# A change to a kernel

A Trainium2 kernel in raw Bass for eight cores. Each change is traced through the code before it is run; then its result is given, and at the end why.

## The inputs

From the reference program:

~~~python
D_MODEL = 1024
BATCH = 32
SEQ = 256
DEPTH = 1
DEC_BATCH = 4
DEC_SEQ = 2048
PAST_LEN = 512
GRID_W = 64
N_HEADS = 8
HEAD_DIM = 64
D_ATT = N_HEADS * HEAD_DIM
N_POOL_GROUPS = 4
POOL_WINDOWS = (2, 4, 8, 16)
D_POOL = 512
POOL_GROUP_DIM = D_POOL // N_POOL_GROUPS
N_BRANCHES = 2
D_IN = D_POOL + 3 * D_ATT + N_BRANCHES * D_MODEL
D_FF = 2816
NA_KH = 8
NA_KW = 16
Q_BLOCK = 128
N_MOD = 9
EPS = 1e-6
NEG = -1e30
kernel_name = "hybrid_pool_natten_macaron_step"
def setup_inputs(seed: int = 0) -> dict:
    key = jax.random.key(seed)
    ks = jax.random.split(key, 32)
    f32 = jnp.float32
    def nrm(k, shape, scale=1.0):
        return jax.random.normal(k, shape, f32) * scale
    def gain(k, shape):
        return 1.0 + 0.1 * jax.random.normal(k, shape, f32)
    D = D_MODEL
    return {
        "x_prompt": nrm(ks[0], (BATCH, SEQ, D)),
        "x_sample": nrm(ks[1], (DEC_BATCH, DEC_SEQ, D)),
        "cache_k": nrm(ks[2], (DEC_BATCH, DEPTH, PAST_LEN, N_HEADS, HEAD_DIM)),
        "cache_v": nrm(ks[3], (DEC_BATCH, DEPTH, PAST_LEN, N_HEADS, HEAD_DIM)),
        "c": nrm(ks[4], (DEC_BATCH, D)),
        "c_ctx": nrm(ks[5], (D,)),
        "w_ada": nrm(ks[6], (DEPTH, D, N_MOD * D), D ** -0.5),
        "b_ada": nrm(ks[7], (DEPTH, N_MOD * D), 0.02),
        "g_ff1": gain(ks[8], (DEPTH, D)),
        "w_ff1_in": nrm(ks[9], (DEPTH, D, 2 * D_FF), D ** -0.5),
        "w_ff1_out": nrm(ks[10], (DEPTH, D_FF, D), D_FF ** -0.5),
        "g_mix": gain(ks[11], (DEPTH, D)),
        "w_in": nrm(ks[12], (DEPTH, D, D_IN), D ** -0.5),
        "q_gain": gain(ks[13], (DEPTH, HEAD_DIM)),
        "k_gain": gain(ks[14], (DEPTH, HEAD_DIM)),
        "w_pool": nrm(ks[15], (DEPTH, N_POOL_GROUPS, POOL_GROUP_DIM, POOL_GROUP_DIM), POOL_GROUP_DIM ** -0.5),
        "pool_scale": gain(ks[16], (DEPTH, D_POOL)),
        "rpb": nrm(ks[17], (DEPTH, N_HEADS, 2 * NA_KH - 1, 2 * NA_KW - 1), 0.1),
        "w_br_pool": nrm(ks[18], (DEPTH, D_POOL, D), D_POOL ** -0.5),
        "w_br_att": nrm(ks[19], (DEPTH, D_ATT, D), D_ATT ** -0.5),
        "w_out": nrm(ks[20], (DEPTH, D, D), D ** -0.5),
        "g_ff2": gain(ks[21], (DEPTH, D)),
        "w_ff2_in": nrm(ks[22], (DEPTH, D, 2 * D_FF), D ** -0.5),
        "w_ff2_out": nrm(ks[23], (DEPTH, D_FF, D), D_FF ** -0.5),
    }
~~~

## The kernel

This version passes the check below. Parts that the changes do not touch are left out, as marked.

~~~python
import contextlib
import numpy as np
import concourse.bass as bass
import concourse.mybir as mybir
from concourse.bass_utils import run_bass_kernel_spmd
F32 = mybir.dt.float32
BF16 = mybir.dt.bfloat16
AF = mybir.ActivationFunctionType
ALU = mybir.AluOpType
D = 1024
DFF = 2816
NJ = DFF // 128
NBLK = NJ // 2
# ... lines 14 to 17 left out
NOWN = NTOK_P + NTOK_S
# ... lines 19 to 26 left out
TT_ALL = [(0, 512, 0), (512, 512, 0), (1024, 512, 1), (1536, 512, 1), (2048, 256, 1)]
# ... lines 28 to 52 left out
def weight_units():
    units = []
    units += [("ada", u) for u in range(36)]
    for which in range(2):
# ... lines 57 to 60 left out
    units += [("wo", u) for u in range(4)]
# ... lines 62 to 65 left out
class Ring:
    def __init__(self, banks):
        self.banks = banks
        self.i = 0
    def next(self):
        b = self.banks[self.i % len(self.banks)]
        self.i += 1
        return b
class Norm:
    def __init__(self, i, stage, tile, sq, sc, mo, bufs=2):
        self.i = i
        self.stage = stage
        self.tile = tile
        self.sq = [sq[c % len(sq)] for c in range(8)]
        self.sc = [sc[c % len(sc)] for c in range(8)]
        self.mo = [mo[c % len(mo)] for c in range(8)]
# ... lines 82 to 88 stand in the diff
    alive = True
    for cost in main:
        m += cost
        while alive and s * total_main < m * total_side:
            try:
                s += next(side)
            except StopIteration:
                alive = False
    for _ in side:
        pass
def weave_gen(main, total_main, side, total_side):
    m = s = 0.0
    alive = True
    for cost in main:
        m += cost
        yield cost
        while alive and s * total_main < m * total_side:
            try:
                c = next(side)
            except StopIteration:
                alive = False
                break
            s += c
            yield c
    for c in side:
        yield c
def chain(*gens):
    for g in gens:
        for c in g:
            yield c
def run_all(gen):
    for _ in gen:
        pass
class Order:
# ... lines 123 to 126 left out
        self.bank = {}
# ... lines 128 to 134 left out
    def put(self, *step, bank=None):
        assert step not in self.nth, step
        self.nth[step] = self.kinds.get(step[0], 0)
        self.kinds[step[0]] = self.nth[step] + 1
        if bank is not None:
            self.bank[step] = bank
        self.steps.append(step)
    def after(self, *step):
        return self.nth[step] + 1
    def total(self, kind):
        return self.kinds[kind]
    def weight_sequence(self):
# ... lines 147 to 158 left out
        def wo(half):
# ... lines 160 to 173 left out
        for nm in ("q", "k", "p", "v"):
            win(0, nm)
        for nm in ("q", "k", "v"):
# ... lines 177 to 199 left out
    def give_back(self, *tag):
        self.free.append(self.slot[self.wpos[tag]])
        self.load()
def norm_order(o, nm, stat_banks, gap=0):
    i = nm.i
    for c in range(8):
        o.put("sq", i, c)
        yield 1
    for _ in range(gap):
        yield 1
    o.put("stat", i, bank=stat_banks.next())
    for _ in range(gap - 1):
        yield 1
    o.put("rstd", i)
    yield 1
    for c in range(8):
        o.put("sc", i, c)
        if gap:
            yield 1
            if c:
                o.put("mod", i, c - 1)
        else:
            o.put("mod", i, c)
            yield 1
# ... lines 224 to 229 stand in the diff
        o.give_back("ada", u)
def ff_order(o, which, tiles, rings, side):
    def pump(k):
        while k > 0 and side:
            try:
                next(side[0][1])
                k -= 1
            except StopIteration:
                side.pop(0)
    ntt = len(tiles)
    items = [(b, step) for b in range(NBLK) for step in range(ntt)]
    prev = None
    for cur in items + [None]:
        b, step = cur if cur else (NBLK, 0)
        first, last = which == 0 and b == 0, b >= NBLK - 1
        while side and side[0][0] <= step and not last:
# ... lines 246 to 249 left out
        def gate_up(jj):
# ... lines 251 to 253 left out
            o.put(*gu, bank=(rings["A"].next(), rings["A"].next()))
            if riders:
                o.put(*o.rider[gu], bank=rings["DN"].next())
                if jj == 1:
                    o.give_back("ada", riders[jj][0])
        if cur:
            gate_up(0)
            pump(3)
            if first and step + 1 < ntt:
                run_all(norm_order(o, NORMS[step + 1], rings["B"]))
            if first and step == 1:
                bank = rings["C"].next()
                ada_order(o, range(8, 12), bank)
                o.put("adaev", 8, 4, bank=bank)
                o.put("der", 2)
        for m in range(8):
# ... lines 270 to 272 left out
            if prev:
                o.put("dn", which, prev[0], tiles[prev[1]], m, bank=rings["DN"].next())
                if which == 1 and prev[0] == NBLK - 1:
                    o.put("out", tiles[prev[1]], m)
# ... lines 277 to 279 left out
            o.give_back("ffu", which, b)
        if prev and which == 0 and prev[0] == NBLK - 1:
# ... lines 282 to 288 stand in the diff
                o.put("mixconst")
            if which == 0 and prev[0] == 9:
                for i in range(3, 9):
                    o.put("der", i)
        prev = cur
    return side
def qk_order(o, half, nm, dense, stat):
    tiles = HALF_TILES[half] + ((4,) if half == 1 and nm == "k" else ())
    late = []
    for t in tiles:
        for hp in range(4):
            o.put("qk", half, nm, t, hp, bank=dense.next())
            late.append((half, nm, t, hp))
            if len(late) > 1:
                o.put("qkn", *late.pop(0), bank=stat.next())
            yield 2.0 * TT_ALL[t][1] / 512
    for u in range(2):
        o.give_back("win", half, nm, u)
    for x in late:
        o.put("qkn", *x, bank=stat.next())
def v_order(o, half, dense):
    o.put("vones", half)
    for i in range(NKV[half] // 128):
        o.put("v", half, i, bank=dense.next())
        yield 1.75
    for u in range(2):
        o.give_back("win", half, "v", u)
def pool_mix_order(o, half, g, dense):
    for ti in range(2):
        o.put("pmix", half, g, ti, bank=dense.next())
def p_order(o, half, dense, keep):
    late = []
    for g in range(4):
        if half == 0 and g == 0:
            o.put("ppad")
        if half == 1:
            o.put("phalo", g, bank=dense.next())
            yield 0.5
        for ti in range(2):
            o.put("p", half, g, ti, bank=dense.next())
            yield 1.75
        if g % 2 == 1:
            o.give_back("win", half, "p", g // 2)
        o.put("psum", half, g, 0)
        yield 0.25
        for x in late:
            pool_mix_order(o, half, x, dense)
        late = []
        for lvl in range(1, g + 1):
            o.put("psum", half, g, lvl)
            yield 0.25
        o.put("pedge", half, g)
        yield 0.25
        o.put("pdiff", half, g)
        yield 0.25
        if not keep:
            late.append(g)
    yield 0.25
    yield 0.25
    for x in late:
        pool_mix_order(o, half, x, dense)
# ... lines 350 to 396 left out
def merge_order(o, half, dense, jps):
    for jp in jps:
        for bb in range(2):
            for ti in range(2):
                for x in range(2):
                    o.put("gate", half, 2 * jp + bb, ti, x, bank=dense.next())
                    yield 1.75
                    o.put("br", half, 2 * jp + bb, ti, x, bank=dense.next())
                    yield 0.9
        for tag in ("g0", "br", "g1"):
            o.give_back(tag, half, jp)
def wo_order(o, half, dense):
    for ti in range(2):
        for m in range(8):
            o.put("wo", half, ti, m, bank=dense.next())
            yield 1.75
    for mu in range(4):
        o.give_back("wo", half, mu)
def make_order():
    o = Order()
    rings = {"A": Ring([0, 1, 2, 3]), "B": Ring([4, 5]), "C": Ring([6, 7]), "DN": Ring([4, 5, 6, 7])}
    o.put("xload", 0)
    o.load()
    for c in range(8):
        o.put("sq", 0, c)
    bank = rings["C"].next()
    ada_order(o, range(0, 4), bank)
    o.put("stat", 0, bank=rings["B"].next())
    ada_order(o, range(4, 8), bank)
    for t in (1, 2, 3, 4):
        o.put("xload", t)
    o.put("rstd", 0)
    for c in range(8):
        o.put("sc", 0, c)
    o.put("adaev", 0, 8, bank=bank)
    o.put("der", 0)
    o.put("der", 1)
# ... lines 434 to 444 stand in the diff
          ctx_order(o), 32.0)
    d3 = Ring([6, 7])
    weave(weave_gen(merge_order(o, 0, d3, range(4)), 64.0, p_order(o, 1, d3, True), 23.0), 108.0,
# ... lines 448 to 450 left out
    d4 = Ring([0, 1, 2, 3, 6, 7])
    for g in range(4):
        pool_mix_order(o, 1, g, d4)
    run_all(merge_order(o, 1, d4, [0]))
    run_all(wo_order(o, 0, d4))
    o.put("xreload", 2)
    o.put("xreload", 3)
    weave(merge_order(o, 1, d4, [1, 2, 3]), 64.0,
          chain(norm_order(o, NORMS[10], rings["B"], gap=4), norm_order(o, NORMS[11], rings["B"], gap=4)), 52.0)
    wg = wo_order(o, 1, d4)
    for _ in range(8):
        next(wg)
    weave(wg, 14.0, norm_order(o, NORMS[12], rings["B"], gap=4), 20.0)
    left = ff_order(o, 1, (0, 1, 2, 3), rings, [(3, norm_order(o, NORMS[13], rings["B"], gap=4))])
    assert not left and o.loaded == len(o.wseq)
# ... lines 466 to 470 left out
    def wait_ge(self, sem, value):
        if value > self.passed.get(sem.name, 0):
            self.passed[sem.name] = value
            self.e.wait_ge(sem, value)
# ... lines 475 to 493 left out
def build_program():
# ... lines 495 to 512 left out
    yo = dout("yoT", [128, 8, NOWN])
# ... lines 514 to 517 left out
    after, total, BANK = o.after, o.total, o.bank
    with es:
# ... lines 520 to 523 left out
        sig = {name: sem(name) for name in SIGNALS}
        ld_x = [sem("ld_x%d" % i) for i in range(10)]
        ld_w = [sem("ld_w%d" % i) for i in range(NSLOT)]
        spilled = [sem("spilled%d" % i) for i in range(4)]
# ... lines 528 to 531 left out
        def mem(off, nbytes, dtype, pattern=None, **dims):
            assert off % 4 == 0 and nbytes % 4 == 0 and off + nbytes <= NARENA * 4
            v = arena_t[:, off // 4:(off + nbytes) // 4]
            if dtype == BF16:
                v = v.bitcast(BF16)
            if pattern is not None:
                v = v.rearrange(pattern, **dims)
            return v
# ... lines 540 to 544 left out
        XT = [take(16384, F32, "p (c t) -> p c t", c=8) for _ in range(4)]
# ... lines 546 to 551 left out
        DER = take(576, F32, "p (i c k) -> p i c k", i=9, c=8)
# ... lines 553 to 566 left out
        oX = [0, 16384, 32768, 49152]
        oS = top[0]
        oYT = oS + 8192
        oRS = oYT + 8192
        oTB = oRS + 4096
        oF = oTB + 4096
        oXH = oF + 8192
        oG = oXH + 8256
        XH = mem(oXH, 8192, F32, "p (c t) -> p c t", c=8)
        RS = mem(oRS, 4096, F32, "p (s t) -> p s t", s=2)
# ... lines 577 to 591 stand in the diff
        KNF = mem(oG + 8192, 8192, F32, "p (s t) -> p s t", s=4)
        VST = mem(oG + 16384, 8192, F32, "p (s t) -> p s t", s=4)
        PRC = mem(oG + 24576, 4096, BF16, "p (s h t) -> p s h t", s=2, h=2)
        PRW = mem(oG, 10240, BF16, "p (s h t) -> p s h t", s=2, h=2)
# ... lines 596 to 625 stand in the diff
            if st[0] == "sq":
                name = "sq_" + NORMS[st[1]].sq[st[2]]
                SQ_AT[st[1:]] = (sig[name], cnt.add(name))
            elif st[0] == "sc":
                name = "sc_" + NORMS[st[1]].sc[st[2]]
                SC_AT[st[1:]] = (sig[name], cnt.add(name))
            elif st[0] == "mod":
                name = "xn_" + NORMS[st[1]].mo[st[2]]
                MOD_AT[st[1:]] = (sig[name], cnt.add(name))
            elif st[0] in ("psum", "pedge"):
                PS_AT[st] = cnt.add("ps")
            elif st[0] == "adaev":
# ... lines 638 to 640 left out
            elif st[0] == "adap":
# ... lines 642 to 648 left out
        def norm_of(stage, t):
            return 5 * stage + t
        def normed(q, i):
            for c in range(8):
                q.wait_ge(*MOD_AT[i, c])
# ... lines 654 to 661 left out
        def unit_done(tag):
# ... lines 663 to 670 left out
                return sig["dn"], after("dn", tag[1], tag[2], last_tile(tag[1]), 7)
# ... lines 672 to 683 left out
            return sig["wom"], after("wo", tag[1], 1, 2 * tag[2] + 1)
# ... lines 685 to 694 left out
        for n in range(16):
            sq, hp = ctx_at(n)
            ATT_AT[0, hp, sq // 2] = (sig["cat"], after("cturn", n))
# ... lines 698 to 700 left out
        def tile_ready(q, i, c):
            stage, t = NORMS[i].stage, NORMS[i].tile
            if stage == 0:
                q.wait_ge(ld_x[2 * t + c // 4], 16)
            elif stage == 1:
                q.wait_ge(sig["up"], after("gu", 0, NBLK - 1, t, 1))
                q.wait_ge(sig["y"], after("dn", 0, NBLK - 1, t, c))
            else:
# ... lines 709 to 717 stand in the diff
        @block.tensor
        def tensor_program(e):
            q = Queue(e)
# ... lines 721 to 725 left out
            def dense(b, w, cs, t, i, done, rider=None):
                n = TT_ALL[t][1]
                for kc in range(8):
                    q.wait_ge(*MOD_AT[i, kc])
                    mm = e.matmul(bank_ap(b)[:, 0:n], lhsT=w[:, kc, cs], rhs=xnview(kc, t),
                                  start=kc == 0, stop=kc == 7)
                    if rider:
                        _kind, u, bb = rider
                        if kc == 0:
                            take_bank(BANK[rider], sig["mod"], ADA_AT[u, bb])
                            unit_landed(q, ("ada", u))
                        am = e.matmul(bank_ap(BANK[rider])[:, 0:2],
# ... lines 738 to 742 left out
            def ada(u):
                group, units = next((g, n) for g, n in ADA_GROUPS if g <= u < g + n)
                b = BANK["ada", u]
                if u == group:
                    take_bank(b, sig["mod"], ADA_AT[u, 1])
# ... lines 748 to 756 left out
            def stat(i):
# ... lines 758 to 765 left out
                mm.then_inc(sig["stat"], 1)
# ... lines 767 to 777 left out
            def dn(which, b, t, m):
# ... lines 779 to 787 left out
                mm.then_inc(sig["dn"], 1)
# ... lines 789 to 803 left out
            def v(half, i):
# ... lines 805 to 810 left out
                for kc in range(8):
                    tag = ("win", half, "v", kc // 4)
                    unit_landed(q, tag)
                    q.wait_ge(*MOD_AT[norm_of(1, tk // 512), kc])
# ... lines 815 to 817 left out
            def phalo(g):
# ... lines 819 to 823 left out
                for kc in range(8):
                    q.wait_ge(*MOD_AT[norm_of(1, 4), kc])
# ... lines 826 to 844 left out
            def cs(n):
                sq, hp = ctx_at(n)
                for h in range(2):
                    take_bank(h, sig["cexp"], n + 1)
                q.wait_ge(sig["qn"], after("qkn", 0, "q", sq // 2, hp))
                q.wait_ge(sig["kcast"], 4 * (sq // 2) + hp + 1)
# ... lines 851 to 858 left out
            def cpv(n):
                sq, hp = ctx_at(n)
# ... lines 861 to 863 left out
                q.wait_ge(sig["vb"], after("v", 0, 2 * sq + 1))
# ... lines 865 to 938 left out
            def br(half, j, ti, x):
# ... lines 940 to 944 left out
                for kc in range(4):
# ... lines 946 to 949 left out
                    mm = e.matmul(bank_ap(b), lhsT=unit_view(tag)[:, 4 * x + kc, j % 2 * 128:j % 2 * 128 + 128],
                                  rhs=src[:, kc, ti * 512:(ti + 1) * 512], start=kc == 0, stop=kc == 3)
                mm.then_inc(sig["br"], 1)
            def wo(half, ti, m):
                b = BANK["wo", half, ti, m]
                take_bank(b, sig["wo"], after("wo", half, ti, m))
                tag = ("wo", half, m // 2)
                unit_landed(q, tag)
                for j in range(8):
                    q.wait_ge(sig["mrg"], merge_turn(half, j, ti) + 1)
                    mm = e.matmul(bank_ap(b), lhsT=unit_view(tag)[:, j, m % 2 * 128:m % 2 * 128 + 128],
                                  rhs=MRG[half][j][:, ti * 512:(ti + 1) * 512], start=j == 0, stop=j == 7)
                mm.then_inc(sig["wom"], 1)
            do = dict(ada=ada, stat=stat, gu=gu, dn=dn, qk=qk, qkn=qkn, v=v, phalo=phalo, p=p, pmix=pmix, cs=cs,
                      cpv=cpv, cturn=cturn, ls=ls, lpv=lpv, lturn=lturn, gate=gate, br=br, wo=wo)
# ... lines 965 to 968 left out
        def scalar_program(e):
# ... lines 970 to 972 left out
            def sq(i, c):
                if NORMS[i].sq[c] != "a":
# ... lines 975 to 981 stand in the diff
                if i >= 2:
                    for c in range(8):
                        q.wait_ge(*SC_AT[i - 2, c])
                q.wait_ge(sig["consts"], 2)
                q.wait_ge(sig["stat"], i + 1)
                e.activation(out=r, in_=bank_ap(BANK["stat", i])[:, 0:n], func=AF.Ln, bias=EPSC,
                             scale=1.0).then_inc(sig["ln"], 1)
                q.wait_ge(sig["ln"], i + 1)
                e.activation(out=r, in_=r, func=AF.Exp, scale=-0.5).then_inc(sig["rstd"], 1)
            def mod(i, c):
                nm = NORMS[i]
                if nm.mo[c] != "a":
                    return
# ... lines 995 to 1001 stand in the diff
                n = TT_ALL[t][1]
                k = after("gu", which, b, t, jj)
# ... lines 1004 to 1007 left out
                e.activation(out=SIL[:, (k - 1) % 2, 0:n], in_=bank_ap(BANK["gu", which, b, t, jj][0])[:, 0:n],
                             func=AF.Silu).then_inc(sig["sil"], 1)
            def qk(half, nm, t, hp):
                n = TT_ALL[t][1]
# ... lines 1012 to 1014 left out
                e.activation(out=SQ[:, (k - 1) % 2, 0:n], in_=bank_ap(BANK["qk", half, nm, t, hp])[:, 0:n],
                             func=AF.Square).then_inc(sig["qsq"], 1)
            def qkn(half, nm, t, hp):
                n = TT_ALL[t][1]
# ... lines 1019 to 1022 left out
                e.activation(out=r, in_=bank_ap(BANK["qkn", half, nm, t, hp])[:, 0:n], func=AF.Ln, bias=EPSC,
# ... lines 1024 to 1026 left out
            def v(half, i):
# ... lines 1028 to 1032 left out
                e.activation(out=VST[:, i % 4, :], in_=bank_ap(BANK["v", 0, i]), func=AF.Copy).then_inc(sig["vst"], 1)
            def pmix(half, g, ti):
# ... lines 1035 to 1038 left out
                e.activation(out=YT[:, g, ti * 512:(ti + 1) * 512], in_=bank_ap(BANK["pmix", half, g, ti]),
                             func=AF.Identity, scale=PSC[:, g:g + 1]).then_inc(sig["yt"], 1)
# ... lines 1041 to 1054 left out
            def lexp(n, g):
# ... lines 1056 to 1061 left out
                elif n >= 2:
# ... lines 1063 to 1067 left out
            def gate(half, j, ti, x):
# ... lines 1069 to 1073 left out
                e.activation(out=SG[:, turn % 2 * 2 + x, :], in_=bank_ap(BANK["gate", half, j, ti, x]), func=AF.Tanh,
                             scale=0.5).then_inc(sig["tanh"], 1)
            do = dict(sq=sq, rstd=rstd, mod=mod, gu=gu, qk=qk, qkn=qkn, v=v, pmix=pmix, cexp=cexp, ebexp=ebexp,
# ... lines 1077 to 1081 left out
        def vector_program(e):
# ... lines 1083 to 1089 left out
            def sq(i, c):
                if NORMS[i].sq[c] != "v":
# ... lines 1092 to 1105 stand in the diff
                if nm.mo[c] != "v":
                    return
# ... lines 1108 to 1114 stand in the diff
            def adaev(group, units):
                b, b0, nb = BANK["adaev", group, units], 2 * group, 2 * units
                q.wait_ge(sig["ld_bada"], 16)
                q.wait_ge(sig["ada"], after("ada", group + units - 1))
                for k in range(2):
                    ev = e.tensor_tensor(out=MODT[:, b0:b0 + nb, k],
                                         in0=bank_ap(b)[:, 0:2 * nb].rearrange("p (b k) -> p b k", k=2)[:, :, k],
                                         in1=BADA[:, b0:b0 + nb], op=ALU.add)
                ev.then_inc(sig["mod"], 1)
            def adap(u, bb):
# ... lines 1125 to 1127 left out
                e.tensor_scalar(out=MODT[:, k, :], in0=bank_ap(BANK["adap", u, bb])[:, 0:2],
                                scalar1=BADA[:, k:k + 1], scalar2=None, op0=ALU.add).then_inc(sig["mod"], 1)
            def der(i):
                src = MODT[:, i * 8:(i + 1) * 8, :]
                q.wait_ge(sig["mod"], ADA_AT[4 * i + 3, 1])
                if i % 3 == 0:
                    d = e.tensor_copy(out=DER[:, i, :, :], in_=src)
                elif i % 3 == 1:
                    q.wait_ge(sig["ld_gn"], 16)
                    for k in range(2):
                        d = e.scalar_tensor_tensor(out=DER[:, i, :, k], in0=src[:, :, k], scalar=1.0,
                                                   in1=GN[:, i // 3, :], op0=ALU.add, op1=ALU.mult)
                else:
                    d = e.tensor_scalar(out=DER[:, i, :, :], in0=src, scalar1=0.5, scalar2=None, op0=ALU.mult)
                d.then_inc(sig["der"], 1)
            def gu(which, b, t, jj):
                n = TT_ALL[t][1]
                k = after("gu", which, b, t, jj)
                turn = HB_TURN[which, b, t]
                if turn >= 2:
                    w2, b2, t2 = HB_TILE[turn - 2]
                    q.wait_ge(sig["dn"], after("dn", w2, b2, t2, 7))
                q.wait_ge(sig["sil"], k)
                q.wait_ge(sig["up"], k)
                e.tensor_tensor(out=HB[:, turn % 2, jj, 0:n], in0=SIL[:, (k - 1) % 2, 0:n],
                                in1=bank_ap(BANK["gu", which, b, t, jj][1])[:, 0:n],
                                op=ALU.mult).then_inc(sig["hb"], 1)
            def dn(which, b, t, m):
# ... lines 1156 to 1163 stand in the diff
                e.tensor_scalar(out=QG, in0=GAINS[:, 0:1], scalar1=0.125, scalar2=None,
                                op0=ALU.mult).then_inc(sig["qg"], 1)
            def qkn(half, nm, t, hp):
                t0, n, _c = TT_ALL[t]
                k = after("qkn", half, nm, t, hp)
                tl0 = t0 - BASE[half]
                ps = bank_ap(BANK["qk", half, nm, t, hp])[:, 0:n]
# ... lines 1171 to 1181 stand in the diff
                                           op0=ALU.mult, op1=ALU.mult).then_inc(sig["qn"], 1)
                elif half == 1:
                    e.scalar_tensor_tensor(out=KT[1][:, hp, tl0:tl0 + n], in0=ps, scalar=KG, in1=rs,
                                           op0=ALU.mult, op1=ALU.mult).then_inc(sig["qn"], 1)
                else:
                    x = 4 * t + hp
                    q.wait_ge(st_nk[x % 4], 16 * (x // 4))
                    e.scalar_tensor_tensor(out=KNF[:, x % 4, 0:n], in0=ps, scalar=KG, in1=rs,
                                           op0=ALU.mult, op1=ALU.mult).then_inc(sig["qn"], 1)
# ... lines 1191 to 1197 stand in the diff
            def v(half, i):
                dst = VB[half][:, i, :, :].rearrange("p h (t d) -> p h t d", t=2)[:, :, :, 0:64]
                if half == 1:
                    src = bank_ap(BANK["v", 1, i])
                    q.wait_ge(sig["v"], after("v", 1, i))
                else:
                    src = VST[:, i % 4, :]
# ... lines 1205 to 1215 stand in the diff
                e.tensor_scalar(out=PP[1][:, 0, 1032:1040], in0=ab[:, 0:8], scalar1=FLG[:, 1:2], scalar2=None,
                                op0=ALU.mult)
                e.tensor_scalar(out=PP[1][:, 0, 0:8], in0=ab[:, 8:16], scalar1=FLG[:, 0:1], scalar2=None,
                                op0=ALU.mult).then_inc(sig["pph"], 1)
            def p(half, g, ti):
                ab = bank_ap(BANK["p", half, g, ti])
                q.wait_ge(sig["dt"], 4 * half + g)
                q.wait_ge(sig["p"], after("p", half, g, ti))
                if half == 1:
                    cp = e.tensor_copy(out=PP[1][:, 0, 8 + ti * 512:8 + (ti + 1) * 512], in_=ab)
                else:
                    cp = e.tensor_copy(out=PP[0][:, 2 * ti:2 * ti + 2, 8:264],
                                       in_=ab.rearrange("p (s l) -> p s l", s=2))
                cp.then_inc(sig["pp"], 1)
# ... lines 1230 to 1244 stand in the diff
                elif lvl == 2:
                    a = e.tensor_tensor(out=ta[:, :, 4:lp - 3], in0=tb[:, :, 2:lp - 5], in1=tb[:, :, 6:lp - 1],
                                        op=ALU.add)
                elif lvl == 3:
# ... lines 1249 to 1251 left out
            def pedge(half, g):
                wb, ls_ = (PSA, PSB)[g % 2][half], PLEN[half][1]
# ... lines 1254 to 1257 left out
                                op=ALU.mult).then_inc(sig["ps"], 1)
            def pdiff(half, g):
# ... lines 1260 to 1267 stand in the diff
                    q.wait_ge(sig["cpv"], 16)
                    q.wait_ge(sig["pm"], 8)
                q.wait_ge(sig["ps"], PS_AT["pedge", half, g])
                e.scalar_tensor_tensor(out=dt.rearrange("p (s l) -> p s l", s=ns), in0=wb[:, :, 8:ls_ + 8],
                                       scalar=1.0 / (2, 4, 8, 16)[g], in1=PP[half][:, :, 8:ls_ + 8],
# ... lines 1273 to 1280 stand in the diff
                q.wait_ge(sig["ct"], n - 1)
                q.wait_ge(sig["crc"], n + 1)
                for x in range(4):
                    d = e.tensor_scalar(out=ON[:, s, x * 64:(x + 1) * 64], in0=ab[:, x * 66:x * 66 + 64],
                                        scalar1=RC[:, s, x:x + 1], scalar2=None, op0=ALU.mult)
                d.then_inc(sig["con"], 1)
            def cturn(n):
                sq, hp = ctx_at(n)
                q.wait_ge(sig["ct"], n + 1)
                e.tensor_copy(out=QT[0][:, hp, sq * 256:(sq + 1) * 256],
                              in_=bank_ap(2 + n % 2)[:, 0:256]).then_inc(sig["cat"], 1)
# ... lines 1292 to 1299 left out
            def lnorm(n):
                s, ab = n % 2, bank_ap(4 + n % 2)
                q.wait_ge(sig["lpv"], after("lpv", n, 2))
                e.reciprocal(out=RC[:, s, 0:2], in_=ab[:, 0:132].rearrange("p (x e) -> p x e", e=66)[:, :, 64]
# ... lines 1304 to 1306 left out
                for x in range(2):
                    d = e.tensor_scalar(out=ON[:, s, x * 64:(x + 1) * 64], in0=ab[:, x * 66:x * 66 + 64],
                                        scalar1=RC[:, s, x:x + 1], scalar2=None, op0=ALU.mult)
                d.then_inc(sig["lon"], 1)
            def lturn(n):
                _e, hp, b = LATS[n]
                q.wait_ge(sig["lt"], n + 1)
                e.tensor_copy(out=QT[1][:, hp, b * 128:(b + 1) * 128],
                              in_=bank_ap(4 + n % 2)[:, 264:392]).then_inc(sig["lat"], 1)
            def br(half, j, ti, x):
# ... lines 1317 to 1322 left out
                e.scalar_tensor_tensor(out=sg, in0=sg, scalar=1.0, in1=bank_ap(BANK["br", half, j, ti, x]),
                                       op0=ALU.add, op1=ALU.mult).then_inc(sig["sgm"], 1)
                if x == 1:
# ... lines 1326 to 1331 left out
                    e.tensor_tensor(out=MRG[half][j][:, ti * 512:(ti + 1) * 512], in0=SG[:, s, :], in1=SG[:, s + 1, :],
                                    op=ALU.add).then_inc(sig["mrg"], 1)
            def wo(half, ti, m):
                t = HALF_TILES[half][ti]
                cond = TT_ALL[t][2]
# ... lines 1337 to 1344 stand in the diff
                      cturn=cturn, lbias=lbias, lnorm=lnorm, lturn=lturn, br=br, wo=wo)
            for kind, *at in o.steps:
# ... lines 1347 to 1349 left out
        def gpsimd_program(e):
# ... lines 1351 to 1356 left out
            def sq(i, c):
                if NORMS[i].sq[c] != "p":
# ... lines 1359 to 1382 stand in the diff
                if kind in do:
                    do[kind](*at)
        @block.sync
        def sync_program(e):
# ... lines 1387 to 1390 left out
            def xload(t):
                t0, n, _c = TT_ALL[t]
                if t:
                    u = (None, 6, 10, 13, 15)[t]
# ... lines 1395 to 1401 stand in the diff
                e.dma_start(out=CST, in_=cst_d[:, :]).then_inc(sig["ld_cst"], 16)
# ... lines 1403 to 1409 stand in the diff
                t0, n, _c = TT_ALL[t]
                x = 4 * t + hp
                q.wait_ge(sig["qn"], after("qkn", half, nm, t, hp))
                e.dma_start(out=nk_d[:, hp, t0:t0 + n], in_=KNF[:, x % 4, 0:n]).then_inc(st_nk[x % 4], 16)
# ... lines 1414 to 1418 left out
            def ebload(ent):
# ... lines 1420 to 1424 left out
                elif ent == 1:
# ... lines 1426 to 1431 left out
            def xreload(t):
                q.wait_ge(spilled[t], 16)
# ... lines 1434 to 1436 left out
                elif t == 1:
                    q.wait_ge(sig["lt"], NLAT)
                elif t == 2:
# ... lines 1440 to 1451 stand in the diff
                if kind in do:
                    do[kind](*at)
# ... lines 1454 to 1465 left out
def pack_weights(inp):
    f = lambda k: np.asarray(inp[k][0], np.float32)
    out = np.empty((len(UNITS), 128, SLOT_ELEMS), np.float32)
    ada, w_in, brp, bra, wo = f("w_ada"), f("w_in"), f("w_br_pool"), f("w_br_att"), f("w_out")
# ... lines 1470 to 1473 left out
    for i, u in enumerate(UNITS):
        if u[0] == "ada":
            v = cols(ada, u[1] * 256)
        elif u[0] == "ffg":
            v = cols(ffi[u[1]], u[2] * 128)
        elif u[0] == "ffu":
# ... lines 1480 to 1574 left out
def kernel(**inputs):
# ... lines 1576 to 1578 left out
    B, S = 32, 256
# ... lines 1580 to 1583 left out
    for i in range(NCORES):
        r = res.results[i]
        b, par = i // 2, i % 2
        yo = r["yoT"].transpose(2, 1, 0).reshape(NOWN, D)
# ... lines 1588 to 1592 left out
~~~

## The check

Each version is built for the chip and then run in the instruction-level simulator with its race detector on. The run must end, and the outputs must be finite and agree with the reference within bounds. A version can fail by a data race, a semaphore race, a deadlock, NaN or inf, wrong values, a read of memory that it has not written, or a refusal by the build. The simulator fills memory that was never written with NaN and refuses most reads of bytes that still belong to an earlier tile.

## Change 1, to the kernel above

~~~diff
--- before.py
+++ after.py
@@ -82,7 +82,7 @@
         self.bufs = bufs
 NORMS = [Norm(0, 0, 0, "va", "v", "av", bufs=8), Norm(1, 0, 1, "a", "v", "a")]
 NORMS += [Norm(t, 0, t, "pppppppa", "vvvp", "a") for t in (2, 3, 4)]
-NORMS += [Norm(5 + t, 1, t, "pa", "vvvp", "a") for t in range(5)]
+NORMS += [Norm(5 + t, 1, t, "p", "v", "a", bufs=0) for t in range(5)]
 NORMS += [Norm(10 + t, 2, t, "pa", "v" if t < 2 else "vvvp", "a") for t in range(4)]
 def weave(main, total_main, side, total_side):
     m = s = 0.0
@@ -224,6 +224,27 @@
     if gap:
         yield 1
         o.put("mod", i, 7)
+def mix_norm_order(o, nm, stat_banks):
+    i = nm.i
+    for c in range(8):
+        o.put("sq", i, c)
+        yield 1
+    for _ in range(5):
+        yield 1
+    o.put("stat", i, bank=stat_banks.next())
+    for _ in range(2):
+        yield 1
+    o.put("rstd", i)
+    for _ in range(3):
+        yield 1
+    for c in range(11):
+        if c < 8:
+            o.put("sc", i, c)
+            yield 1
+        if c >= 3:
+            o.put("mod", i, c - 3)
+            yield 1
+MIX_NORM_STEPS = 34
 def ada_order(o, us, bank):
     for u in us:
         o.put("ada", u, bank=bank)
@@ -282,7 +303,8 @@
             t = tiles[prev[1]]
             if t < 4:
                 o.put("spill", t)
-            side.append((prev[1], norm_order(o, NORMS[5 + t], rings["B"], gap=4)))
+            if t < 2:
+                side.append((prev[1], mix_norm_order(o, NORMS[5 + t], rings["B"])))
         if prev and prev[1] == ntt - 1:
             o.give_back("ffd", which, prev[0])
             if which == 0 and prev[0] == 0:
@@ -434,11 +456,13 @@
     for c in range(8):
         o.put("mod", 0, c)
     left = ff_order(o, 0, (0, 1, 2, 3, 4), rings, [])
-    while left and left[0][0] <= 2:
-        run_all(left.pop(0)[1])
+    for _t, g in left:
+        run_all(g)
     d1, s1 = Ring([0, 1, 2, 3, 4, 5]), Ring([6, 7])
-    weave(qk_order(o, 0, "q", d1, s1), 16.0, chain(*[g for _t, g in left]), 40.0)
-    weave(chain(qk_order(o, 0, "k", d1, s1), v_order(o, 0, d1)), 30.0, p_order(o, 0, d1, False), 21.0)
+    products = weave_gen(chain(qk_order(o, 0, "q", d1, s1), qk_order(o, 0, "k", d1, s1)), 32.0,
+                         chain(v_order(o, 0, d1), p_order(o, 0, d1, False)), 35.0)
+    weave(products, 67.0, chain(*[mix_norm_order(o, NORMS[5 + t], rings["B"]) for t in (2, 3, 4)]),
+          3.0 * MIX_NORM_STEPS)
     o.put("kvc")
     d2, s2 = Ring([4, 5, 6]), Ring([7])
     weave(chain(qk_order(o, 1, "q", d2, s2), qk_order(o, 1, "k", d2, s2), v_order(o, 1, d2)), 54.0,
@@ -577,15 +601,15 @@
         TB = {2: mem(oTB, 4096, F32, "p (s t) -> p s t", s=2), 8: mem(oG, 16384, F32, "p (s t) -> p s t", s=8)}
         HB = mem(oF, 4096, BF16, "p (s j t) -> p s j t", s=2, j=2)
         SIL = mem(oF + 4096, 4096, F32, "p (s t) -> p s t", s=2)
-        QT = (mem(oX[2], 8192, BF16, "p (h t) -> p h t", h=4), mem(oS, 8192, BF16, "p (h t) -> p h t", h=4))
-        KT = (mem(oX[2] + 8192, 8192, BF16, "p (h t) -> p h t", h=4),
-              mem(oX[0], 10240, BF16, "p (h t) -> p h t", h=4))
-        VB = (mem(oX[3], 8448, BF16, "p (i h f) -> p i h f", i=8, h=4),
-              mem(oX[1], 10560, BF16, "p (i h f) -> p i h f", i=10, h=4))
-        KCT = mem(oX[1] + 11616, 4096, BF16, "p (h t) -> p h t", h=4)
-        VC = mem(oX[0] + 10240, 4224, BF16, "p (i h f) -> p i h f", i=4, h=4)
-        RC = mem(oX[1] + 10560, 32, F32, "p (s c) -> p s c", s=2)
-        ON = mem(oX[1] + 10592, 1024, BF16, "p (s t) -> p s t", s=2)
+        QT = (mem(oX[0], 8192, BF16, "p (h t) -> p h t", h=4), mem(oS, 8192, BF16, "p (h t) -> p h t", h=4))
+        KT = (mem(oX[0] + 8192, 8192, BF16, "p (h t) -> p h t", h=4),
+              mem(oX[2], 10240, BF16, "p (h t) -> p h t", h=4))
+        VB = (mem(oX[1], 8448, BF16, "p (i h f) -> p i h f", i=8, h=4),
+              mem(oX[3], 10560, BF16, "p (i h f) -> p i h f", i=10, h=4))
+        KCT = mem(oX[3] + 11616, 4096, BF16, "p (h t) -> p h t", h=4)
+        VC = mem(oX[2] + 10240, 4224, BF16, "p (i h f) -> p i h f", i=4, h=4)
+        RC = mem(oX[3] + 10560, 32, F32, "p (s c) -> p s c", s=2)
+        ON = mem(oX[3] + 10592, 1024, BF16, "p (s t) -> p s t", s=2)
         YT = mem(oYT, 8192, BF16, "p (g t) -> p g t", g=4)
         SQ = mem(oG, 2048, BF16, "p (s t) -> p s t", s=2)
         RSQ = mem(oG + 2048, 6144, F32, "p (s t) -> p s t", s=3)
@@ -596,30 +620,36 @@
         EBS = [mem(oG + 10240 + 6144 * s, 6144, F32) for s in range(2)]
         EBX = [mem(oG + 22528 + 3072 * s, 3072, BF16) for s in range(2)]
         SG = mem(oF, 8192, F32, "p (s t) -> p s t", s=4)
-        MRG = ([mem(oX[2] + 8192 + 2048 * j, 2048, BF16) for j in range(4)]
-               + [mem(oX[3] + 2048 * j, 2048, BF16) for j in range(4)],
+        MRG = ([mem(oX[0] + 8192 + 2048 * j, 2048, BF16) for j in range(4)]
+               + [mem(oX[1] + 2048 * j, 2048, BF16) for j in range(4)],
                [mem(oG + 2048 * j, 2048, BF16) for j in range(8)])
         PLEN = ((4, 256), (1, 1024))
         PP, PSA, PSB, DT = [], [], [], []
         for half, (ns, ls) in enumerate(PLEN):
             nb = ns * (ls + 16) * 4
-            o_b = oF if half == 0 else oX[3] + 8192
-            o_dt = ([oX[3] + 8448, oX[3] + 10496] if half == 0
+            o_p, o_a, o_b = (oS, oTB, oTB + nb) if half == 0 else (oXH, oRS, oX[1] + 8192)
+            o_dt = ([oX[1] + 8448, oX[1] + 10496] if half == 0
                     else [oXH + nb, oXH + nb + 2048, o_b + nb, oRS + nb])
-            PP.append(mem(oXH, nb, F32, "p (s l) -> p s l", s=ns))
-            PSA.append(mem(oRS, nb, F32, "p (s l) -> p s l", s=ns))
+            PP.append(mem(o_p, nb, F32, "p (s l) -> p s l", s=ns))
+            PSA.append(mem(o_a, nb, F32, "p (s l) -> p s l", s=ns))
             PSB.append(mem(o_b, nb, F32, "p (s l) -> p s l", s=ns))
             DT.append([mem(x, 2048, BF16) for x in o_dt])
         def bank_ap(b):
             return psum_t[:, b * 512:(b + 1) * 512]
         def pair_ap(b, n):
             return psum_t[:, b * 512:(b + 2) * 512].rearrange("p (h n) -> p h n", h=2)[:, :, 0:n]
-        def xview(c, t):
-            n = TT_ALL[t][1]
-            return XT[t][:, c, :] if t < 4 else XH[:, c, 0:n]
+        def xtile(t, stage):
+            return XH if t == 4 else XT[(t + 2) % 4 if stage == 2 else t]
+        def xview(c, t, stage):
+            return xtile(t, stage)[:, c, 0:TT_ALL[t][1]]
         def xnview(c, t):
             t0, n, _c = TT_ALL[t]
             return XN[:, c, t0:t0 + n]
+        def scaled(i, c):
+            nm = NORMS[i]
+            if nm.bufs == 0:
+                return xview(c, nm.tile, nm.stage)
+            return TB[nm.bufs][:, c % nm.bufs, 0:TT_ALL[nm.tile][1]]
         SQ_AT, SC_AT, MOD_AT, PS_AT, ADA_AT = {}, {}, {}, {}, {}
         cnt = Count()
         for st in o.steps:
@@ -709,9 +739,11 @@
                 q.wait_ge(sig["mg"], after("gate", t // 2, 7, t % 2, 1))
                 q.wait_ge(sig["wo"], after("wo", t // 2, t % 2, c))
         def scale_ready(q, i, c):
-            if NORMS[i].bufs == 2 and c >= 2:
+            if NORMS[i].bufs == 0 and NORMS[i].tile < 4:
+                q.wait_ge(spilled[NORMS[i].tile], 16)
+            elif NORMS[i].bufs == 2 and c >= 2:
                 q.wait_ge(*MOD_AT[i, c - 2])
-            elif NORMS[i].bufs == 2 and i >= 2:
+            elif NORMS[i].bufs == 2 and NORMS[i - 1].bufs == 2:
                 q.wait_ge(*MOD_AT[i - 1, c + 6])
             q.wait_ge(sig["rstd"], i + 1)
         block = es.enter_context(nc.Block())
@@ -975,7 +1007,7 @@
                     return
                 t = NORMS[i].tile
                 tile_ready(q, i, c)
-                e.activation(out=xnview(c, t), in_=xview(c, t), func=AF.Square).then_inc(sig["sq_a"], 1)
+                e.activation(out=xnview(c, t), in_=xview(c, t, NORMS[i].stage), func=AF.Square).then_inc(sig["sq_a"], 1)
             def rstd(i):
                 n = TT_ALL[NORMS[i].tile][1]
                 r = RS[:, i % 2, 0:n]
@@ -995,7 +1027,7 @@
                 _t0, n, cond = TT_ALL[nm.tile]
                 q.wait_ge(sig["der"], after("der", 3 * nm.stage + 1))
                 q.wait_ge(*SC_AT[i, c])
-                e.activation(out=xnview(c, nm.tile), in_=TB[nm.bufs][:, c % nm.bufs, 0:n], func=AF.Identity,
+                e.activation(out=xnview(c, nm.tile), in_=scaled(i, c), func=AF.Identity,
                              bias=DER[:, 3 * nm.stage, c, cond:cond + 1],
                              scale=DER[:, 3 * nm.stage + 1, c, cond:cond + 1]).then_inc(sig["xn_a"], 1)
             def gu(which, b, t, jj):
@@ -1092,14 +1124,14 @@
                     return
                 t = NORMS[i].tile
                 tile_ready(q, i, c)
-                e.tensor_tensor(out=xnview(c, t), in0=xview(c, t), in1=xview(c, t),
+                e.tensor_tensor(out=xnview(c, t), in0=xview(c, t, NORMS[i].stage), in1=xview(c, t, NORMS[i].stage),
                                 op=ALU.mult).then_inc(sig["sq_v"], 1)
             def sc(i, c):
                 if NORMS[i].sc[c] != "v":
                     return
                 n = TT_ALL[NORMS[i].tile][1]
                 scale_ready(q, i, c)
-                e.tensor_tensor(out=TB[NORMS[i].bufs][:, c % NORMS[i].bufs, 0:n], in0=xview(c, NORMS[i].tile),
+                e.tensor_tensor(out=scaled(i, c), in0=xview(c, NORMS[i].tile, NORMS[i].stage),
                                 in1=RS[:, i % 2, 0:n], op=ALU.mult).then_inc(sig["sc_v"], 1)
             def mod(i, c):
                 nm = NORMS[i]
@@ -1108,7 +1140,7 @@
                 _t0, n, cond = TT_ALL[nm.tile]
                 q.wait_ge(sig["der"], after("der", 3 * nm.stage + 1))
                 q.wait_ge(*SC_AT[i, c])
-                e.tensor_scalar(out=xnview(c, nm.tile), in0=TB[nm.bufs][:, c % nm.bufs, 0:n],
+                e.tensor_scalar(out=xnview(c, nm.tile), in0=scaled(i, c),
                                 scalar1=DER[:, 3 * nm.stage + 1, c, cond:cond + 1],
                                 scalar2=DER[:, 3 * nm.stage, c, cond:cond + 1],
                                 op0=ALU.mult, op1=ALU.add).then_inc(sig["xn_v"], 1)
@@ -1156,8 +1188,8 @@
                 _t0, n, cond = TT_ALL[t]
                 q.wait_ge(sig["der"], after("der", 6 * which + 2))
                 q.wait_ge(sig["dn"], after("dn", which, b, t, m))
-                e.scalar_tensor_tensor(out=xview(m, t), in0=bank_ap(BANK["dn", which, b, t, m])[:, 0:n],
-                                       scalar=DER[:, 6 * which + 2, m, cond:cond + 1], in1=xview(m, t),
+                e.scalar_tensor_tensor(out=xview(m, t, 2 * which), in0=bank_ap(BANK["dn", which, b, t, m])[:, 0:n],
+                                       scalar=DER[:, 6 * which + 2, m, cond:cond + 1], in1=xview(m, t, 2 * which),
                                        op0=ALU.mult, op1=ALU.add).then_inc(sig["y"], 1)
             def mixconst():
                 q.wait_ge(sig["ld_gains"], 16)
@@ -1171,11 +1203,13 @@
                 rs = RSQ[:, (k - 1) % 3, 0:n]
                 q.wait_ge(sig["qg"], 1)
                 if half == 0:
+                    q.wait_ge(spilled[0], 16)
+                    normed(q, norm_of(1, 0))
+                elif nm == "k":
                     q.wait_ge(spilled[2], 16)
                     normed(q, norm_of(1, 2))
-                elif nm == "k":
-                    q.wait_ge(spilled[0], 16)
-                    normed(q, norm_of(1, 0))
+                else:
+                    q.wait_ge(sig["dt"], 4)
                 q.wait_ge(sig["qrs"], k)
                 if nm == "q":
                     e.scalar_tensor_tensor(out=QT[half][:, hp, tl0:tl0 + n], in0=ps, scalar=QG, in1=rs,
@@ -1191,7 +1225,7 @@
                     q.wait_ge(sig["qn"], k)
                     e.tensor_copy(out=KT[0][:, hp, tl0:tl0 + n], in_=KNF[:, x % 4, 0:n]).then_inc(sig["kcast"], 1)
             def vones(half):
-                t = 3 if half == 0 else 1
+                t = 1 if half == 0 else 3
                 q.wait_ge(spilled[t], 16)
                 normed(q, norm_of(1, t))
                 e.memset(VB[half].rearrange("p i h (t e) -> p (i h t) e", t=2)[:, :, 64:66], 1.0)
@@ -1205,11 +1239,11 @@
                     q.wait_ge(sig["vst"], i + 1)
                 e.tensor_copy(out=dst, in_=src.rearrange("p (h t d) -> p h t d", h=4, t=2)).then_inc(sig["vb"], 1)
             def ppad():
-                normed(q, norm_of(1, 4))
                 e.memset(PP[0][:, :, 0:8], 0.0)
                 e.memset(PP[0][:, :, 264:272], 0.0).then_inc(sig["pph"], 1)
             def phalo(g):
                 ab = bank_ap(BANK["phalo", g])
+                normed(q, norm_of(1, 4))
                 q.wait_ge(sig["ld_cst"], 16)
                 q.wait_ge(sig["dt"], 4 + g)
                 q.wait_ge(sig["ph"], g + 1)
@@ -1230,15 +1264,17 @@
             def psum(half, g, lvl):
                 pp, ta, tb, lp = PP[half], PSA[half], PSB[half], PLEN[half][1] + 16
                 if lvl == 0:
+                    if half == 0:
+                        q.wait_ge(sig["dn"], after("dn", 0, NBLK - 1, 4, 7))
+                    else:
+                        normed(q, norm_of(1, 4))
                     q.wait_ge(sig["pph"], 2 + g if half else 1)
                     q.wait_ge(sig["pp"], after("p", half, g, 1))
                     a = e.tensor_tensor(out=ta[:, :, 1:lp], in0=pp[:, :, 0:lp - 1], in1=pp[:, :, 1:lp], op=ALU.add)
                 else:
                     q.wait_ge(sig["ps"], PS_AT["psum", half, g, lvl - 1])
                 if lvl == 1:
-                    if half == 0:
-                        q.wait_ge(sig["dn"], after("dn", 0, NBLK - 1, 4, 7))
-                    else:
+                    if half == 1:
                         q.wait_ge(sig["cpv"], 16)
                         q.wait_ge(sig["pm"], 8)
                     a = e.tensor_tensor(out=tb[:, :, 2:lp - 1], in0=ta[:, :, 1:lp - 2], in1=ta[:, :, 3:lp], op=ALU.add)
@@ -1260,8 +1296,8 @@
                 wb, (ns, ls_) = (PSA, PSB)[g % 2][half], PLEN[half]
                 dt = DT[half][g % len(DT[half])]
                 if half == 0:
-                    q.wait_ge(spilled[3], 16)
-                    normed(q, norm_of(1, 3))
+                    q.wait_ge(spilled[1], 16)
+                    normed(q, norm_of(1, 1))
                     if g >= 2:
                         q.wait_ge(sig["pm"], after("pmix", 0, g - 2, 1))
                 else:
@@ -1273,8 +1309,8 @@
                                        op0=ALU.mult, op1=ALU.subtract).then_inc(sig["dt"], 1)
             def cpv(n):
                 s, ab = n % 2, bank_ap(2 + n % 2)
-                q.wait_ge(spilled[1], 16)
-                normed(q, norm_of(1, 1))
+                q.wait_ge(spilled[3], 16)
+                normed(q, norm_of(1, 3))
                 q.wait_ge(sig["cpv"], n + 1)
                 e.reciprocal(out=RC[:, s, 0:4], in_=ab[:, 0:264].rearrange("p (x e) -> p x e", e=66)[:, :, 64]
                              ).then_inc(sig["crc"], 1)
@@ -1337,8 +1373,8 @@
                 q.wait_ge(sig["der"], after("der", 5))
                 q.wait_ge(reloaded[t], 16)
                 q.wait_ge(sig["wom"], after("wo", half, ti, m))
-                e.scalar_tensor_tensor(out=xview(m, t), in0=bank_ap(BANK["wo", half, ti, m]),
-                                       scalar=DER[:, 5, m, cond:cond + 1], in1=xview(m, t),
+                e.scalar_tensor_tensor(out=xview(m, t, 2), in0=bank_ap(BANK["wo", half, ti, m]),
+                                       scalar=DER[:, 5, m, cond:cond + 1], in1=xview(m, t, 2),
                                        op0=ALU.mult, op1=ALU.add).then_inc(sig["wo"], 1)
             do = dict(sq=sq, sc=sc, mod=mod, adaev=adaev, adap=adap, der=der, gu=gu, dn=dn, mixconst=mixconst, qkn=qkn,
                       vones=vones, v=v, ppad=ppad, phalo=phalo, p=p, psum=psum, pedge=pedge, pdiff=pdiff, cpv=cpv,
@@ -1359,24 +1395,24 @@
                     return
                 t = NORMS[i].tile
                 tile_ready(q, i, c)
-                e.tensor_tensor(out=xnview(c, t), in0=xview(c, t), in1=xview(c, t),
+                e.tensor_tensor(out=xnview(c, t), in0=xview(c, t, NORMS[i].stage), in1=xview(c, t, NORMS[i].stage),
                                 op=ALU.mult).then_inc(sig["sq_p"], 1)
             def sc(i, c):
                 if NORMS[i].sc[c] != "p":
                     return
                 n = TT_ALL[NORMS[i].tile][1]
                 scale_ready(q, i, c)
-                e.tensor_tensor(out=TB[NORMS[i].bufs][:, c % NORMS[i].bufs, 0:n], in0=xview(c, NORMS[i].tile),
+                e.tensor_tensor(out=scaled(i, c), in0=xview(c, NORMS[i].tile, NORMS[i].stage),
                                 in1=RS[:, i % 2, 0:n], op=ALU.mult).then_inc(sig["sc_p"], 1)
             def mixconst():
                 e.dma_start(out=WPOOL, in_=w_pool.rearrange("g c d -> c g d")).then_inc(sig["ld_wpool"], 16)
                 e.dma_start(out=IDENT, in_=id_d[:, :]).then_inc(sig["ld_ident"], 16)
             def kvc():
-                q.wait_ge(spilled[0], 16)
-                normed(q, norm_of(1, 0))
+                q.wait_ge(spilled[2], 16)
+                normed(q, norm_of(1, 2))
                 e.dma_start(out=VC.rearrange("p i h f -> p (i h f)"), in_=cv_d[:, :]).then_inc(sig["ld_vc"], 16)
-                q.wait_ge(spilled[1], 16)
-                normed(q, norm_of(1, 1))
+                q.wait_ge(spilled[3], 16)
+                normed(q, norm_of(1, 3))
                 e.dma_start(out=KCT, in_=ck_d[:, :, :]).then_inc(sig["ld_kct"], 16)
             do = dict(wload=wload, sq=sq, sc=sc, mixconst=mixconst, kvc=kvc)
             for kind, *at in o.steps:
@@ -1395,7 +1431,7 @@
                     q.wait_ge(ld_w[o.slot[u]], 16 * o.landed(u))
                 src = xin[:, 8 * t0:8 * (t0 + n)].rearrange("p (c t) -> p c t", c=8)
                 for h in range(2):
-                    e.dma_start(out=(XT[t] if t < 4 else XH)[:, 4 * h:4 * h + 4, :],
+                    e.dma_start(out=xtile(t, 0)[:, 4 * h:4 * h + 4, :],
                                 in_=src[:, 4 * h:4 * h + 4, :]).then_inc(ld_x[2 * t + h], 16)
             def mixconst():
                 e.dma_start(out=GAINS, in_=gainT[:, :]).then_inc(sig["ld_gains"], 16)
@@ -1403,7 +1439,7 @@
             def spill(t):
                 q.wait_ge(sig["y"], after("dn", 0, NBLK - 1, t, 7))
                 e.dma_start(out=xs_d[:, t * 4096:(t + 1) * 4096],
-                            in_=XT[t].rearrange("p c t -> p (c t)")).then_inc(spilled[t], 16)
+                            in_=xtile(t, 0).rearrange("p c t -> p (c t)")).then_inc(spilled[t], 16)
             def qkn(half, nm, t, hp):
                 if half == 1 or nm == "q":
                     return
@@ -1440,12 +1476,12 @@
                     q.wait_ge(sig["wom"], after("wo", 0, 1, 7))
                 else:
                     q.wait_ge(sig["pm"], total("pmix"))
-                e.dma_start(out=XT[t].rearrange("p c t -> p (c t)"),
+                e.dma_start(out=xtile(t, 2).rearrange("p c t -> p (c t)"),
                             in_=xs_d[:, t * 4096:(t + 1) * 4096]).then_inc(reloaded[t], 16)
             def out(t, m):
                 t0, n, _c = TT_ALL[t]
                 q.wait_ge(sig["y"], after("dn", 1, NBLK - 1, t, m))
-                e.dma_start(out=yo[:, m, t0:t0 + n], in_=xview(m, t)).then_inc(sig["out"], 16)
+                e.dma_start(out=yo[:, m, t0:t0 + n], in_=xview(m, t, 2)).then_inc(sig["out"], 16)
             do = dict(xload=xload, mixconst=mixconst, spill=spill, qkn=qkn, v=v, ebload=ebload, xreload=xreload,
                       out=out)
             for kind, *at in o.steps:
~~~

### Trace

1. The hunks, in order.
- `NORMS[5..9]`: square on `p`, scale on `v`, `bufs=0`.
- `mix_norm_order` is new: 34 yields, with stat and `rstd` two yields apart.
- `ff_order`: only norms 5 and 6 become side work.
- `make_order`: the leftovers run out. Then q, k, v and p of half 0 form one weave, with norms 7 to 9 threaded through it. Ring `d1` is banks 0 to 5, and stats come from `rings["B"]`, banks 4 and 5.
- Arena: half 0 views move to `oX[0]`/`oX[1]`, and half 1 views to `oX[2]`/`oX[3]`. `PP[0]` goes to `oS`, `PSA[0]` to `oTB`, `PSB[0]` behind it, and `PSB[1]` to `oX[1]`.
- `xtile`, `xview` and `scaled`: stage 2 uses slot `(t+2)%4`, and mix norms scale in place.
- `scale_ready`: waits on `spilled` for `bufs == 0`.
- `sq`, `sc`, `mod`, `dn`, `wo`, `out`, `spill`, `xload`, `xreload`: new view names.
- `qkn`, `vones`, `ppad`, `phalo`, `psum`, `pdiff`, `cpv`, `kvc`: waits exchanged.

2. Norm list and scaling. Does the in-place `sc` destroy residual data? `q.wait_ge(spilled[NORMS[i].tile], 16)` holds it until the store has landed. The square has been read by then, since `q.wait_ge(sig["rstd"], i + 1)` follows stat, which needs the squares. Tile 4 has no spill, and the outputs cover only tiles 0 to 3. For norm 10, `NORMS[i - 1].bufs == 2` is false; the `rstd` wait covers its first `TB` write, because its stat follows pmix of half 1 on the PE. Closed.

3. Half 0 pool buffers. `nb` = 4*272*4 = 4352. `PP[0]` is `oS`..`oS+4352`, inside the 8192 bytes of `QT[1]`. Can `QT[1]` be written too early? `else: q.wait_ge(sig["dt"], 4)` waits for all four half 0 `pdiff` instructions, the last readers of `PP[0]`. Closed. `PSA[0]` is `oTB`..`oF+256`, and `PSB[0]` is `oF+256`..`oF+4608`, over `TB[2]`, `HB` and the start of `SIL`. Their first writer waits `sig["dn"], after("dn", 0, NBLK - 1, 4, 7)`, which follows every gate product. Closed.

4. Half 1 pool buffers. `nb` = 1040*4 = 4160. `PP[1]` lies in XH, and `phalo` now has `normed(q, norm_of(1, 4))` ahead of its write. `PSB[1]` at `oX[1]+8192` overlaps 256 bytes of `VB[0]` and then `DT[0]`; level 1 waits `cpv` 16 and `pm` 8. `PSA[1]` over `RS` follows norm 9's modulates. Closed.

5. Tile swap. Tile 2 reloads into XT[0], where half 0's `QT` and `MRG[0]` lie, and the printed `xreload(2)` still waits `wom`. Tile 0 goes to XT[2], with half 1's `KT`. Views and reload slots turn by the same two. Closed as far as printed; some reload waits are left out.

6. The new weave, by hand. Inside `products` the test is s*32 < m*35. A half 0 qk costs 2.0 and a v costs 1.75. The first trips, with `d1` banks:
- qk0 bank 0, outer M = 2.0. The limit is 2.1875, so v0 takes bank 1 (M = 3.75) and v1 takes bank 2 (M = 5.5, inner s = 3.5).
- qk1 bank 3, M = 7.5. The limit is 4.375, so v2 takes bank 4 (M = 9.25, inner s = 5.25).
- qk2 bank 5, M = 11.25.

7. The outer weave tests s*67 < M*102. In `mix_norm_order`, calls 1 to 8 are squares, 9 to 13 empty yields, 14 puts stat, 15 is empty and 16 puts `rstd`.
- At M = 7.5: 765; s = 11 gives 737 and s = 12 gives 804, so s stops at 12.
- At M = 9.25: 943.5; s = 12 (804), 13 (871) and 14 (938) all pass, so calls 13, 14 and 15 run and s = 15 (1005) stops. Stat 7 is put here, after v2.
- At M = 11.25: 1147.5, so call 16 puts `rstd` 7, after qk2 was put.
The global order is therefore v2, stat 7, qk2 (with qkn1 behind it), `rstd` 7.

8. Which bank has stat 7? `rings["B"]` is [4, 5]. Norm 0 takes the first entry in `make_order`. Norms 1 to 4 take the next four in block 0, and norms 5 and 6 the next two, run in order. Stat i so gets bank 4 + i%2 and stat 7 gets bank 5. The printed uses of the ring are only these; a few short lines of `ff_order` are left out.

9. Can qk2 on the PE take bank 5? Its previous holder is stat 7, whose only reader is the `Ln` activation of `rstd(7)`: `in_=bank_ap(BANK["stat", i])`, which counts `sig["ln"]`. The bodies of `take_bank` and of the PE `qk` are left out; a guarded bank must wait for that read. ScalarE executes its steps in `o.steps` order, and its `qk` step, the `Square` that reads `BANK["qk", half, nm, t, hp]`, lies before `rstd` 7. That read must wait for qk2's matmul. The PE waits for ScalarE's `rstd` 7, while ScalarE stands at qk2's square waiting for the PE. The Trainium skill's PSUM page states strict FIFO for ScalarE and program order for matmuls, so neither side steps around the other. This is a cycle.

10. Did the former order have it? Its weave had q alone beside norms 8 and 9, 5 side steps per qk. Stat 8 (bank 4) and its `rstd` came before qk0, in `ff_order`. Stat 9 (bank 5) came after qk2 and its `rstd` after qk3, which held bank 3. No cycle there. The new v allocations shift qk2 onto bank 5.

11. The other direction: could a stat meet the bank of the latest qk, whose `qkn` is still to come? For stat 7 the pending product is qk1 in bank 3, so that form does not arise at this point. The later stats are not reached.

12. Weighing. The memory moves and exchanged waits close as printed. The fault is the bank 5 cycle between PE qk2 and ScalarE `rstd` 7. It follows from the fixed order, not from timing, so every schedule meets it. Without a guard on the bank the same place would be an overwrite, but the passing design calls `take_bank` throughout. The forecast is a deadlock early in the half 0 projections.

Verdict before the run: it deadlocks (chance of passing: 10 in 100).

### Result

The version deadlocked.

~~~text
DeadlockException: Deadlock detected!
simulate(): machine quiescent with 5 timeline(s) still parked — deadlock:
  Core 0: ACT waits for PE, PE waits for ACT.
  Core 0: ACT is stuck at I-11300 (EventSemaphore, just before kernel.py:1047): s_qk (Sem132) is 2 and must be >= 3. PE I-4271 (Matmult, kernel.py:762) would add 1, but comes 9 instructions after I-4262, where PE is stuck; 33 more instructions would add to it.
  Core 0: PE is stuck at I-4262 (EventSemaphore, just before kernel.py:762): s_ln (Sem116) is 7 and must be >= 8. ACT I-11307 (Activation, kernel.py:1019) would add 1, but comes 7 instructions after I-11300, where ACT is stuck; 6 more instructions would add to it.
  Core 0: SP is stuck at I-16672 (EventSemaphore, just before kernel.py:1454): s_vst (Sem140) is 3 and must be >= 4. ACT I-11311 (Activation, kernel.py:1065) would add 1, but comes 11 instructions after I-11300, where ACT is stuck; 4 more instructions would add to it.
  Core 0: DVE is stuck at I-14045 (EventSemaphore, just before kernel.py:1215): s_qrs (Sem136) is 1 and must be >= 2. ACT I-11305 (Activation, kernel.py:1058) would add 1, but comes 5 instructions after I-11300, where ACT is stuck; 34 more instructions would add to it.
  Core 0: PL is stuck at I-16415 (EventSemaphore, just before kernel.py:1392): s_v (Sem139) is 3 and must be >= 8. PE I-4283 (Matmult, kernel.py:847) would add 1, but comes 21 instructions after I-4262, where PE is stuck; 14 more instructions would add to it.
~~~

## Trying a fix

Step 9 found it: PE's `s_ln` 7, needing 8, is `rstd` 7's read of bank 5; ACT's `s_qk` 2, needing 3, is qk2. Stats need a ring apart from `d1`; `s1` serves and leaves `d1` six banks. Resetting `rings["B"]` keeps norms 10 to 13 on their former banks.

~~~diff
--- before.py
+++ after.py
@@ -462,6 +462,7 @@
     products = weave_gen(chain(qk_order(o, 0, "q", d1, s1), qk_order(o, 0, "k", d1, s1)), 32.0,
                          chain(v_order(o, 0, d1), p_order(o, 0, d1, False)), 35.0)
-    weave(products, 67.0, chain(*[mix_norm_order(o, NORMS[5 + t], rings["B"]) for t in (2, 3, 4)]),
+    weave(products, 67.0, chain(*[mix_norm_order(o, NORMS[5 + t], s1) for t in (2, 3, 4)]),
           3.0 * MIX_NORM_STEPS)
+    rings["B"] = Ring([4, 5])
     o.put("kvc")
     d2, s2 = Ring([4, 5, 6]), Ring([7])
~~~

No dense product now shares a bank with stats 7 to 9. A qk trip yields at least three norm calls, so at most one `qkn` falls between stat and `rstd`, and it takes the other `s1` bank. At most three v, p or pmix allocations lie between successive qks, safe with six banks. The remaining risk is a race in the moved buffers or in left-out reload waits, which the deadlock would have hidden. Chance of passing: 82 in 100.

The patched version passed the check.

The run confirms that, with stats 7 to 9 on `s1`, the program ends with right values; the patched version was not run on a chip. The patch cures the cycle and keeps the new weave. It gives up separate banks for `qkn` and these stats. No run tested the `rings["B"]` reset alone. "Stats need a ring apart from `d1`" is too strong: putting `rstd` next to stat in `mix_norm_order` would also break this cycle.

## Why change 1 failed

The rule is the code's: each engine performs its steps in `o.steps` order and the PE waits before it reuses a bank, so no product may take a bank whose read is put, on the same engine, behind that product's own reader. Before the change only the counts of the weaves kept the shared banks clear. A chip should hang too, since neither the `Ln` nor the matmuls can pass the blocked step.

The trace in hindsight. The forecast was right, by the right cause. Steps 6 to 9 decided it, and their banks, sums and order recount correctly. Step 9 rested on the left-out body of `take_bank`; the message's `s_ln` wait settles that doubt. Step 8 left open a few `ff_order` lines, and the stall fits its bank 5. Step 10, on the former kernel, takes norm 8 as all but finished when its weave starts, which rests on left-out `ff_order` lines; with that start its counts hold, and that kernel passed. The failing run did not reach the end of the buffer closures of steps 2 to 5, but the patched version keeps those lines and passed.

To carry over. When interleaved work shares PSUM banks between two rings, list the bank of each product and check that no product takes a bank whose pending read stands, on an in-order engine, behind a step that first waits for that product. Rerun this count whenever a weave gains steps or its costs change.
